# A change to a kernel

A Trainium2 kernel in raw Bass. Each change is traced through the code before it is run; then its result is given, and at the end why.

## The inputs

From the reference program:

~~~python
D_MODEL = 1024
BATCH = 1
SEQ = 512
DEPTH = 2
GRID_W = 64
CTX_LEN = 256
HEAD_DIM = 64
ROPE_BASE = 10000.0
EPS = 1e-6
NEG = -1e30
A_Q_HEADS = D_MODEL // (2 * HEAD_DIM)
A_KV_HEADS = 2
WINDOW = 128
BLOCK = 128
B_DV = 128
B_DK = 64
B_HEADS = D_MODEL // (2 * B_DV)
GATE_RANK = 16
GATE_TAU = 16.0
GLA_CHUNK = 64
C_HEADS = D_MODEL // HEAD_DIM
NA_ROWS = 8
NA_COLS = 16
NA_QCOLS = 16
NA_KCOLS = 32
D_FF = -(-8 * D_MODEL // (3 * 256)) * 256
A_Q = A_Q_HEADS * HEAD_DIM
A_KV = A_KV_HEADS * HEAD_DIM
B_QK = B_HEADS * B_DK
B_V = B_HEADS * B_DV
AB_SIZES = (A_Q, A_KV, A_KV, B_QK, B_QK, B_V, B_V, GATE_RANK, GATE_RANK)
AB_SPLITS = [int(s) for s in np.cumsum(AB_SIZES)[:-1]]
AB_IN = int(sum(AB_SIZES))
AB_OUT = A_Q + B_V
N_EVEN = (DEPTH + 1) // 2
N_ODD = DEPTH // 2
kernel_name = "hybrid_window_gla_natten_dit_block"
_drawn_inputs = setup_inputs
def setup_inputs(seed: int = 0) -> dict:
    key = jax.random.key(seed)
    ks = jax.random.split(key, 24)
    f32 = jnp.float32
    nrm = lambda k, shape, fan_in: jax.random.normal(k, shape, f32) * fan_in ** -0.5
    gain = lambda k, shape: 1.0 + 0.02 * jax.random.normal(k, shape, f32)
    return {
        "x": jax.random.normal(ks[0], (BATCH, SEQ, D_MODEL), f32),
        "c": jax.random.normal(ks[1], (BATCH, D_MODEL), f32),
        "ctx": jax.random.normal(ks[2], (BATCH, CTX_LEN, D_MODEL), f32),
        "c_ctx": jax.random.normal(ks[3], (D_MODEL,), f32),
        "w_mod": 0.5 * nrm(ks[4], (DEPTH, D_MODEL, 6 * D_MODEL), D_MODEL),
        "b_mod": 0.02 * jax.random.normal(ks[5], (DEPTH, 6 * D_MODEL), f32),
        "g_mix_pre": gain(ks[6], (DEPTH, D_MODEL)),
        "g_mix_post": gain(ks[7], (DEPTH, D_MODEL)),
        "g_ffn_pre": gain(ks[8], (DEPTH, D_MODEL)),
        "g_ffn_post": gain(ks[9], (DEPTH, D_MODEL)),
        "w_ffn_in": nrm(ks[10], (DEPTH, D_MODEL, 2 * D_FF), D_MODEL),
        "w_ffn_out": nrm(ks[11], (DEPTH, D_FF, D_MODEL), D_FF),
        "ab_w_in": nrm(ks[12], (N_EVEN, D_MODEL, AB_IN), D_MODEL),
        "ab_w_out": nrm(ks[13], (N_EVEN, AB_OUT, D_MODEL), AB_OUT),
        "a_sink": jax.random.normal(ks[14], (N_EVEN, A_Q_HEADS), f32),
        "gla_gate_f_w": nrm(ks[15], (N_EVEN, GATE_RANK, B_QK), GATE_RANK),
        "gla_gate_f_b": 0.1 * jax.random.normal(ks[16], (N_EVEN, B_QK), f32),
        "gla_gate_b_w": nrm(ks[17], (N_EVEN, GATE_RANK, B_QK), GATE_RANK),
        "gla_gate_b_b": 0.1 * jax.random.normal(ks[18], (N_EVEN, B_QK), f32),
        "gla_norm_g": gain(ks[19], (N_EVEN, B_V)),
        "na_w_in": nrm(ks[20], (N_ODD, D_MODEL, 3 * D_MODEL), D_MODEL),
        "na_w_out": nrm(ks[21], (N_ODD, D_MODEL, D_MODEL), D_MODEL),
        "na_rel_bias": 0.1 * jax.random.normal(ks[22], (N_ODD, C_HEADS, 2 * NA_ROWS - 1, 2 * NA_COLS - 1), f32),
    }
def setup_inputs(seed=0):
    import zlib
    import numpy as np
    out = dict(_drawn_inputs(seed))
    spreads = {}
    factors = {'g_mix_pre': 4.401,
     'g_mix_post': 7.03,
     'g_ffn_pre': 5.18,
     'g_ffn_post': 7.042,
     'a_sink': 64.0,
     'gla_gate_f_b': 5.285,
     'gla_gate_b_b': 6.475,
     'gla_norm_g': 8.0,
     'na_rel_bias': 8.0}
    for name, (base, spread) in spreads.items():
        noise = np.random.default_rng([zlib.crc32(name.encode()), seed]).standard_normal(out[name].shape)
        drawn = base * np.exp(spread * noise) if base else spread * noise
        out[name] = __import__('jax').numpy.asarray(drawn.astype(out[name].dtype))
    for name, factor in factors.items():
        out[name] = (out[name] * factor).astype(out[name].dtype)
    return out
~~~

## The kernel

This version passes the check below. Parts that the changes do not touch are left out, as marked.

~~~python
from contextlib import ExitStack
import numpy as np
import concourse.bass as bass
from concourse import mybir
F32, F32R, BF16 = mybir.dt.float32, mybir.dt.float32r, mybir.dt.bfloat16
ALU, ACT = mybir.AluOpType, mybir.ActivationFunctionType
AX = mybir.AxisListType.X
P = 128
D = 1024
KT = D // P
SEQ, CTX = 512, 256
LT, CT = SEQ // P, CTX // P
NT = LT + CT
TOK = SEQ + CTX
# ... lines 15 to 17 left out
AQ, AKV, BQK, BV, RANK = 512, 128, 256, 512, 16
C_AQ, C_AK, C_AV = 0, AQ, AQ + AKV
C_BQ = C_AV + AKV
C_BK = C_BQ + BQK
C_BV = C_BK + BQK
C_BO = C_BV + BV
AB_IN = C_BO + BV + 2 * RANK
CH = 64
GRID = 64
EPS = 1e-6
NEG = -1e30
SCALE = 0.125
RAW, RING = 3, 3
KEPT = RING
BIAS_ROW = 31
BIAS_HEAD = 15 * BIAS_ROW
BIAS_PAD = 16
# ... lines 35 to 41 stand in the diff
    nf = 16
    inv = (10000.0 ** (-np.arange(nf, dtype=np.float32) / nf)).astype(np.float32)
    t = np.arange(SEQ)
    ang = [(t // GRID).astype(np.float32)[None] * inv[:, None], (t % GRID).astype(np.float32)[None] * inv[:, None]]
    cos, sin = np.zeros((P, SEQ), np.float32), np.zeros((P, SEQ), np.float32)
    for p in range(P):
        a = ang[(p % 64) // 32][p % 16]
        cos[p] = np.cos(a)
# ... lines 50 to 56 left out
    for tile in range(LT):
        qc = 16 * tile + col(np.arange(P))
        cs = np.clip(qc - 8, 0, GRID - 16)[:, None]
        kc = np.concatenate([8 * first + col(np.arange(CH * n)) for first, n in near_runs(tile)])[None]
# ... lines 61 to 65 left out
def weight_units(a):
    units, start = [], {}
    def begin(name):
        start[name] = len(units)
    def fm(w, parts):
        src = w.rearrange("(k p) n -> p k n", p=P)
        units.append([("fm", at, width, src[:, :, c:c + width]) for at, c, width in parts])
    def tm(w, k, parts):
        units.append([("tm", at, width, w[k * P:(k + 1) * P, c:c + width]) for at, c, width in parts])
    def ffn_in(name, l, js):
        begin(name)
        for j in js:
            fm(a["w_ffn_in"][l], [(0, j * P, P)])
            fm(a["w_ffn_in"][l], [(0, DFF + j * P, P)])
    def rows(name, w, ks):
        begin(name)
        for k in ks:
            tm(w, k, [(0, 0, D)])
# ... lines 84 to 93 stand in the diff
    parts += [[(0, C_AQ + 64 * j, 64), (64, C_AQ + 64 * (j + 4), 64)] for j in range(4)]
    for part in parts:
        fm(w, part)
    w = a["ab_w_out"][0]
    for name, n in (("out0L", KT), ("out0C", KT - KEPT)):
        begin(name)
        for k in range(n):
            if k < 4:
                units.append([("top", 0, D, w[64 * k:64 * k + 64]), ("bottom", 0, D, w[64 * k + 256:64 * k + 320])])
            else:
                tm(w, k, [(0, 0, D)])
    for half in range(2):
        ffn_in(("fi0L", half), 0, range(FH * half, FH * half + FH))
        rows(("fo0L", half), a["w_ffn_out"][0], range(FH * half, FH * half + FH))
    ffn_in("fi0C", 0, range(FT))
    rows("fo0C", a["w_ffn_out"][0], range(FT))
# ... lines 110 to 114 left out
    for k in range(KT):
        tm(w, k, [(0, 2 * D, D)])
    begin("v1C")
    for k in range(KT - KEPT):
        tm(w, k, [(0, 2 * D, D)])
    rows("out1L", a["na_w_out"][0], range(KT))
    for half in range(2):
        ffn_in(("fi1L", half), 1, range(FH * half, FH * half + FH))
        rows(("fo1L", half), a["w_ffn_out"][1], range(FH * half, FH * half + FH))
    return units, start
# ... lines 125 to 127 left out
def projection_steps():
    rows = {(0, 0): 3, (0, 1): 3, (1, 0): 2, (1, 1): 2, (2, 0): 2, (2, 1): 2, (3, 0): 2}
    steps, m = {}, 3 * KT
    for at, n in rows.items():
        steps.setdefault(at, []).append(("rows", list(range(m, m + n))))
        m += n
    for at, names in {
            (0, 0): (("z", 2), ("z", 3), ("columns", 2)), (0, 1): (("z", 4), ("z", 5)),
            (1, 1): (("cum", 0), ("cum", 1), ("columns", 3)), (2, 0): (("cum", 2), ("cum", 3), ("cum", 4)),
            (2, 1): (("cum", 5), ("kt", 0), ("kt", 1)), (3, 0): (("kt", 2), ("kt", 3), ("kt", 4)),
            (3, 1): (("kt", 5), ("columns", 4)), (4, 0): (("ds", 0), ("ds", 1)), (4, 1): (("ds", 2), ("ds", 3)),
            (5, 0): (("ds", 4), ("ds", 5)), (5, 1): (("ds", 6), ("ds", 7)), (6, 0): (("ds", 8), ("ds", 9)),
# ... lines 140 to 148 left out
def late_rows():
# ... lines 150 to 154 left out
    steps["v0"] = list(range(2 * KT, 3 * KT))
# ... lines 156 to 168 left out
def key_runs(layer, t, x):
    if layer == 1:
        near, at = [], 2 * P * x
        for first, n in near_runs(t):
            near.append((at, CH * first, CH * n))
            at += CH * n
        return near + [(2 * P, SEQ, CTX)] if x == 0 else [(0, SEQ, CTX)] + near
    runs = []
    for at, u in enumerate(window_keys(t)):
# ... lines 178 to 181 left out
        else:
            runs.append((at * P, u * P, P))
    return runs
def build(nc, a, out):
    units, start = weight_units(a)
    late_steps, late_loads = late_rows()
    n_units = len(units)
    landed_value, count = [], [0] * RAW
    for u, parts in enumerate(units):
        count[u % RAW] += 16 * len(parts)
        landed_value.append(count[u % RAW])
    def unit_width(u):
        return sum(width for layout, _, width, _ in units[u] if layout != "bottom") * {"fm": KT, "four": 4}.get(units[u][0][0], 1)
    def sp(name):
        return start[name]
# ... lines 197 to 200 left out
    by_dve[sp("v0")] = True
    low_no = [sum(x == by_dve[u] for x in by_dve[:u]) for u in range(n_units)]
    with ExitStack() as ctx:
        def sb(name, shape, dt=F32, scope=ctx):
            return scope.enter_context(nc.sbuf_tensor(name, shape, dt))
# ... lines 206 to 216 left out
            sb("before", [P, D], scope=early)
            rel = sb("rel", [P, 2, 8, BIAS_RUN], scope=early)
            on1 = sb("on1", [P, 2 * P], scope=early)
        with ExitStack() as early:
            sb("before_r", [P, 5 * D], scope=early)
            r_tok = sb("r_tok", [P, NT, 2 * RANK], scope=early)
        gate_rows = nc.dram_tensor("gate_rows", (4, 2, D), F32).ap()
# ... lines 224 to 253 left out
        with ExitStack() as s1:
# ... lines 255 to 260 left out
            b_v = sb("b_v", [P, NT, BV], scope=s1)
# ... lines 262 to 264 left out
            r_t = sb("r_t", [33, TOK], scope=s1)
            gw = sb("gw", [33, 2 * BQK], scope=s1)
            a_k = sb("a_k", [P, TOK], scope=s1)
            a_v = sb("a_v", [P, NT, AKV], scope=s1)
# ... lines 269 to 299 left out
        PS = ctx.enter_context(nc.psum_tensor("ps", [P, 8, 512], F32))
        def ps(bank, lo, hi, p0=0, p1=P):
            return PS[p0:p1].rearrange("p b n -> p (b n)")[:, bank * 512 + lo:bank * 512 + hi]
# ... lines 303 to 308 left out
        gl_min, gl_av, r_out, r_turned, r_in, rope_in = map(sem, ("gl_min", "gl_av", "r_out", "r_turned", "r_in", "rope_in"))
# ... lines 310 to 321 left out
        (v_act, v_dve, fe_act, fe_dve, rope_m, rope_done, bo_done, fe1_act) = map(sem, (
            "v_act", "v_dve", "fe_act", "fe_dve", "rope_m", "rope_done", "bo_done", "fe1_act"))
# ... lines 324 to 336 left out
        TM = [("v0", 6), ("out0L", 4), ("out0C", 2), (("fo0L", 0), 4), (("fo0L", 1), 4), ("fo0C", 2), ("v1L", 4),
# ... lines 338 to 353 left out
            if i == tiles - 1:
                eng.wait_ge(w_used, sp(name) + k_units)
            else:
                eng.wait_ge(tm_done, base + i + 1)
        def slot_free(eng, u):
            for n, name in enumerate(("out0C", "v1C")):
                if sp(name) <= u < sp(name) + KEPT:
                    eng.wait_ge(w_again, n * KEPT + u - sp(name) + 1)
# ... lines 362 to 367 stand in the diff
            return (w_lo_dve if by_dve[s] else w_lo_done), low_no[s] + 1
        def gate_load(eng, j):
            eng.wait_ge(gate_out, 16 * (j + 1))
            if j == 1:
                eng.wait_ge(mod_summed, 6)
            if gb_after[j]:
                eng.wait_ge(post_n, gb_after[j])
            else:
                eng.wait_ge(gl_o, NT)
            rows, n = gate_rows[j], 2 if j < 2 else 1
            eng.dma_start(gate_b[:, 0:n], bass.AP(rows.tensor, rows.offset, [[0, P], [D, n], [1, D]]))\
# ... lines 379 to 428 left out
        def in0_rows(i, half):
            return [m for name, x in in0_steps.get((i, half), ()) if name == "rows" for m in x]
# ... lines 431 to 462 left out
        def turned(name, t, k, n):
            dst, src = full_of(name, t)[:, k, :], ps(pre_bank(name, n), k * P, (k + 1) * P)
            if name == "mix1" and t < LT:
                return (dst.rearrange("p (b r c) -> p r b c", b=8, c=8), src.rearrange("p (r b c) -> p r b c", b=8, c=8))
            return dst, src
        def rel_load(g, part=0):
            b, r = divmod(part, 8)
            p = 64 * b + 8 * r
            first = BIAS_PAD + (8 * g + 7) * BIAS_HEAD + (7 - r) * BIAS_ROW - 1 - 8 * b
            first = 2 * BIAS_PAD + 16 * BIAS_HEAD - 1 - (first + BIAS_RUN - 1)
            return rel[p:p + 8, g], bass.AP(a["rel_rev"].tensor, first, [[1, 8], [BIAS_HEAD, 8], [1, BIAS_RUN]])
# ... lines 474 to 515 left out
        def _(sync):
# ... lines 517 to 519 left out
            for name in ("g_mix_pre", "g_mix_post", "g_ffn_pre", "g_ffn_post", "gla_norm_g"):
                src = a[name].rearrange("l (r n) -> (l r) n", n=P)
                n = src.shape[0]
                sync.dma_start(par_rows[at:at + n, 1, :], src).then_inc(par_in, 16)
                at += n
            for src in (a["c"].rearrange("b (r n) -> (b r) n", n=P), a["c_ctx"].rearrange("(r n) -> r n", n=P)):
                sync.dma_start(par_rows[at:at + KT, 1, :], src).then_inc(par_in, 16)
# ... lines 527 to 530 left out
            for u, parts in enumerate(units):
                if u in (sp("v0") + 1, sp("v0") + 2):
                    first = KT + 4 * (u - sp("v0") - 1)
                    for m in range(first, first + 4):
                        mod_load(sync, m)
                if u == sp("v0") + RAW:
                    for dst, src in ((mask_in[:, 0:LT * 2 * P], a["k_near"]), (mask_in[:, LT * 2 * P:], a["k_window"]),
                                     (tri[:].rearrange("p a n -> p (a n)"), a["k_tri"])):
                        sync.dma_start(dst, src).then_inc(consts_in, 16)
                if u == sp("v0") + RAW + 2:
# ... lines 541 to 550 left out
                if u == sp("in0") + 11:
                    sync.wait_ge(gl_q, NT)
                    sync.wait_ge(gl_k, NT)
                    for dst, src in ((cos, a["k_cos"]), (sin, a["k_sin"])):
                        sync.dma_start(dst, src).then_inc(rope_in, 16)
# ... lines 556 to 560 left out
                for layout, at, width, src in parts:
# ... lines 562 to 569 left out
                    sync.dma_start(dst, src).then_inc(landed[u % RAW], 16)
# ... lines 571 to 575 left out
        def _(pool):
# ... lines 577 to 582 left out
            def feed(s):
                while fed[0] <= s:
                    if not by_dve[fed[0]]:
                        low_part(pool, fed[0])
                    fed[0] += 1
# ... lines 588 to 640 left out
            for p, (t, g, f) in enumerate(PAIRS[1]):
# ... lines 642 to 657 left out
                if p < 4:
                    if p == 0:
                        pool.wait_ge(pre_xs, PRE["mix1"] + NT)
                    pool.wait_ge(v_act, NT + LT)
                    u, rows = (2, 0, 3, 1)[p], slice(0, 64) if p % 2 == 0 else slice(64, P)
                    pool.wait_ge(at_b, 2 * (p + 1))
                    pool.tensor_copy(v_mix[rows, p // 2, :], c_v[rows, u, :]).then_inc(v_mixed, 1)
# ... lines 665 to 680 left out
        def _(act):
            fed = [0]
            junk_written = []
            def square(src, ssq, done, value, into=junk):
                if junk_written:
                    act.wait_ge(*junk_written.pop())
                act.activation(into[:, 0:src.shape[1]], src, ACT.Square, accum_out=ssq).then_inc(done, 1)
                junk_written.append((done, value))
            def feed(s):
                while fed[0] <= min(s, n_units - 1):
                    u = fed[0]
                    width = unit_width(u)
                    act.wait_ge(landed[u % RAW], landed_value[u])
                    slot_free(act, u)
                    act.activation(w_hi[:, u % RING, 0:width], w_raw[:, u % RAW, 0:width],
                                   ACT.Copy).then_inc(w_hi_done, 1)
                    fed[0] += 1
            def mod_copy(b):
# ... lines 699 to 704 left out
                act.activation(row_place(b), ps(mod_bank(b), 0, 256), ACT.Copy).then_inc(mod_copied, 1)
# ... lines 706 to 721 left out
            def pre_round(name, i, tiles):
# ... lines 723 to 725 left out
                act.activation(tile_of(h_hi, name, t), full_tile(name, t), ACT.Copy).then_inc(pre_hi, 1)
            def post_square(name, i, k_units=None):
                n = POST[name] + i
                if k_units is None:
                    act.wait_ge(post_y, n_y[name] + i + 1)
                    src = y_half[:, i, :]
                else:
                    wait_tm(act, tm_name[name], i, k_units)
                    src = ps(tm_bank(name, i), 0, D)
                square(src, ssq_post[:, n:n + 1], post_ssq, n + 1)
            def gate_store(j):
# ... lines 737 to 740 left out
                act.activation(tri[0:2 * KT, 0, :], ps(GATE_BANK[j], 0, P, 0, 2 * KT), ACT.Copy).then_inc(gate_copied, 1)
# ... lines 742 to 744 left out
            def ffn_in(name, n_js, width, hooks=None, in_front=None):
                s, f0 = sp(name), FI[name]
                for j in range(n_js):
# ... lines 748 to 758 left out
                    act.activation(hid_hi[:, j * width:(j + 1) * width], hid_f[:, f % 2, 0:width], ACT.Copy)\
# ... lines 760 to 765 left out
            def attention(layer, meanwhile):
                pairs, q0, c0 = PAIRS[layer], PAIR0[layer], CHUNK0[layer]
                prob = (prob0, prob1)[layer]
                def evacuate(p):
# ... lines 770 to 773 left out
                    act.activation(turned_probs(layer, p)[:, 0, 0:m], ps(4, 0, m), ACT.Copy).then_inc(at_ea, 1)
                    if s_cols(layer, p) > m:
                        act.wait_ge(at_t5, fifths(layer, p))
                        act.activation(turned_probs(layer, p)[:, :, m:m + P],
                                       ps(4, 0, 2 * P).rearrange("p (x n) -> p x n", x=2), ACT.Copy).then_inc(at_e5, 1)
# ... lines 779 to 786 left out
                def inverse_rows(c):
# ... lines 788 to 790 left out
                    act.activation(mixed_out(layer), ps(6 + (c0 + c) % 2, 2 * P, 4 * P), ACT.Copy).then_inc(at_rc, 1)
                def high(c):
                    t, g, f = pairs[2 * c]
                    src = mixed_out(layer).rearrange("p (f n) -> p f n", f=2)
                    act.wait_ge(at_on, c0 + c + 1)
                    if layer == 0:
                        act.activation(h_hi[:, f:f + 2, t * P:(t + 1) * P], src, ACT.Copy).then_inc(at_hi, 1)
                        return
                    for i in range(2):
                        dst, order = group_out(layer, t, g, f + i)
                        last = act.activation(dst(h_hi), order(src[:, i]), ACT.Copy)
# ... lines 802 to 821 left out
            act.dma_start(gw[0:RANK, 0:BQK], a["gla_gate_f_w"][0]).then_inc(gw_in, 16)
            act.dma_start(gw[RANK:2 * RANK, BQK:], a["gla_gate_b_w"][0]).then_inc(gw_in, 16)
            act.dma_start(gw[2 * RANK:, 0:BQK], a["gla_gate_f_b"]).then_inc(gw_in, 16)
            act.dma_start(gw[2 * RANK:, BQK:], a["gla_gate_b_b"]).then_inc(gw_in, 16)
# ... lines 826 to 829 left out
            def take_turned(i):
                act.wait_ge(pre_tr, i + 1)
                act.activation(x_t[:, 0:4, i * P:(i + 1) * P],
                               ps(pre_bank("mix0", i), 0, 4 * P).rearrange("p (k n) -> p k n", k=4),
                               ACT.Copy).then_inc(pre_half, 1)
# ... lines 835 to 840 left out
            feed(sp("v0"))
# ... lines 842 to 845 left out
            for k in range(KT):
                if k == KT // 2:
                    mod_copy(1)
                if k in (0, KT // 2):
                    act.wait_ge(mod_done, 1 if k == 0 else 2)
                    act.wait_ge(*(mod_half, 1) if k == 0 else (mod_der, 1))
                for lc, cols in enumerate((slice(0, SEQ), slice(SEQ, TOK))):
                    last = act.activation(h_hi[:, k, cols], x_t[:, k, cols], ACT.Identity,
                                          bias=mod_col[:, 0, lc, k:k + 1], scale=pre_a[:, 0, lc, k:k + 1])
                last.then_inc(*(x_hi, 1) if k < KT - 1 else (pre_hi, NT))
                if k in (1, 3):
                    feed(sp("v0") + 1 + k // 2)
# ... lines 858 to 864 stand in the diff
                lat, con = ps(2 * (i % 2), 0, SEQ), ps(2 * (i % 2) + 1, 0, CTX)
                if i >= 8:
                    dst = a_k if i == 8 else a_q[:, i - 9]
                    act.activation(dst[:, SEQ:], con, ACT.Copy).then_inc(fe_act, 1)
                    return
                if i < 2:
                    dst, fn, scale = b_k[:, i], ACT.Copy, 1.0
                    if i == 0:
                        act.wait_ge(masks_done, 1)
                elif i < 4:
                    dst, fn, scale = b_q[:, i - 2], ACT.Copy, SCALE
# ... lines 876 to 879 left out
            def gla_decay(n):
                t = GLA_TILES[n]
                act.wait_ge(gl_cum, n + 1)
                src = ps((4, 5, 4, 5, 6, 4)[n], 0, 512).rearrange("p (m n) -> p m n", m=4)
                act.activation(qg[:, :, t * P:(t + 1) * P], src, ACT.Exp, scale=1.0 / 16).then_inc(gl_eq, 1)
                act.activation(kg[:, :, t * P:(t + 1) * P], src, ACT.Exp, scale=-1.0 / 16).then_inc(gl_ek, 1)
# ... lines 886 to 952 left out
            ffn_in("fi0C", FT, CTX, hooks, in_front)
# ... lines 954 to 959 left out
            for i in range(16):
# ... lines 961 to 969 left out
                if i < KT:
                    act.activation(c_q[:, i, :], ps(bank, 0, SEQ), ACT.Copy, scale=SCALE).then_inc(fe1_act, 1)
# ... lines 972 to 976 left out
                else:
                    act.activation(c_k[:, i - KT, 0:SEQ], ps(bank, 0, SEQ), ACT.Copy)
                    act.activation(c_k[:, i - KT, SEQ:], ps(bank + 1, 0, CTX), ACT.Copy).then_inc(fe1_act, 1)
            def layer1_values(name, tiles, n):
                for i, t in enumerate(tiles):
                    wait_tm(act, name, i, n)
                    act.activation(c_v[:, t, :], ps(tm_bank(name, i), 0, D), ACT.Copy).then_inc(v_act, 1)
# ... lines 984 to 1014 left out
        def _(dve):
# ... lines 1016 to 1046 left out
            def post_norm(name, i, t, k_units=None):
                n, lc = POST[name] + i, int(t >= LT)
                src = ps(tm_bank(name, i), 0, D) if k_units else y_half[:, i, :]
# ... lines 1050 to 1068 left out
            def modulation(b):
# ... lines 1070 to 1073 left out
                rows = ps(column_bank(b), 0, 256).rearrange("p (j g v) -> p v g j", j=2, g=4)[:, 0:2]
# ... lines 1075 to 1104 left out
            def feed(s):
                while fed[0] <= s:
                    if by_dve[fed[0]]:
                        low_part(dve, fed[0])
                    fed[0] += 1
# ... lines 1110 to 1128 left out
            def attention(layer):
# ... lines 1130 to 1188 left out
                def low(c):
                    t, g, f = pairs[2 * c]
                    src = mixed_out(layer).rearrange("p (f n) -> p f n", f=2)
                    dve.wait_ge(at_hi, c0 + c + 1)
                    if layer == 0:
                        cols = slice(t * P, (t + 1) * P)
                        dve.tensor_tensor(h_lo[:, f:f + 2, cols], src, h_hi[:, f:f + 2, cols].bitcast(F32),
                                          ALU.subtract).then_inc(at_lo, 1)
                        return
                    for i in range(2):
                        dst, order = group_out(layer, t, g, f + i)
                        last = dve.tensor_tensor(dst(h_lo), order(src[:, i]), dst(h_hi).bitcast(F32), ALU.subtract)
# ... lines 1201 to 1216 left out
            dve.memset(r_t[32:33, :], 1.0)
# ... lines 1218 to 1232 left out
            feed(sp("v0"))
            def modulation_half(h):
                dve.wait_ge(mod_turned, h + 1)
                rows = ps(column_bank(h), 0, 256).rearrange("p (j g v) -> p v g j", j=2, g=4)[:, 0:2]
                for b in range(2):
# ... lines 1238 to 1240 left out
                    last = dve.tensor_tensor(mod_col[:, b, :, cols].rearrange("p v (g j) -> p v g j", j=2),
                                             rows[:, :, 2 * b:2 * b + 2], bias.rearrange("p v (g j) -> p v g j", j=2), ALU.add)
# ... lines 1243 to 1249 left out
            def modulate(k):
                if k >= 2:
                    dve.wait_ge(x_lo, k - 1)
                for lc, cols in enumerate((slice(0, SEQ), slice(SEQ, TOK))):
# ... lines 1254 to 1272 left out
                if k == 1:
                    modulated_low(0)
                if k < KT:
                    modulate(k)
                if k > 1 and k != KT // 2:
                    modulated_low(k - 1)
            dve.wait_ge(consts_in, 16 * 3)
            dve.tensor_copy(window_b[:], mask_in[:, LT * 2 * P:])
# ... lines 1281 to 1294 stand in the diff
                dve.tensor_scalar(kg_t[:, n, :], z, 0.0, None, ALU.min).then_inc(gl_min, 1)
                dve.wait_ge(gl_min, n + 1)
                dve.scalar_tensor_tensor(la[:, n, :], kg_t[:, n, :], 2.0, z, ALU.mult, ALU.subtract)\
                    .then_inc(gl_abs, 1)
            def gla_keys(n):
                t = GLA_TILES[n]
                cols = slice(t * P, (t + 1) * P)
                dve.wait_ge(gl_eq, n + 1)
# ... lines 1303 to 1313 left out
            def gla_state(i):
# ... lines 1315 to 1326 left out
                for d, chunk in enumerate((f_order[i], b_order[i])):
# ... lines 1328 to 1446 left out
            ffn_in("fi0C", FT, CTX, hooks)
# ... lines 1448 to 1481 left out
        def _(pe):
            readers = {}
            def claim(*banks):
                for b in banks:
                    for s, v in readers.pop(b, ()):
                        pe.wait_ge(s, v)
            def read_by(banks, *who):
                for b in banks:
                    readers[b] = who
# ... lines 1491 to 1570 left out
            def modulation_rows(todo):
                for m in todo:
# ... lines 1573 to 1582 left out
                    if k == KT - 1:
                        read_by((bank,), (mod_copied, b + 1))
            def modulation_sum(b):
                bank = mod_bank(b)
                claim(bank)
                pe.wait_ge(small_done, 4)
                pe.wait_ge(mod_acc, sums_done(KT * (b + 1) - 1))
                for lane in range(lanes(b)):
                    for g in range(4):
                        mm = pe.matmul(ps(bank, 0, 256, 32 * g, 32 * g + 32), one_hot[:, 1 - lane:33 - lane],
                                       sum_place(b, lane)[:, 256 * g:256 * g + 256], start=lane == 0,
                                       stop=lane == lanes(b) - 1, skip_group_check=True)
                mm.then_inc(mod_summed, 1)
                read_by((bank,), (mod_copied, b + 1))
            def modulation_columns(b):
                bank = column_bank(b)
                claim(bank)
# ... lines 1600 to 1603 left out
                read_by((bank,), (mod_done, b + 1))
            def pre_turn(name, tiles):
                for i in tiles:
                    n = PRE[name] + i
                    b = pre_bank(name, n)
                    claim(b, b + 1)
# ... lines 1610 to 1613 left out
                    read_by((b, b + 1), (pre_full, n + 1), (pre_half, n + 1))
            def gate_turn(j):
                bank = GATE_BANK[j]
                claim(bank)
# ... lines 1618 to 1620 left out
                read_by((bank,), (gate_copied, j + 1))
            def ffn_in(name, n_js, col0, width, hooks=None, halves=None):
                s, f0 = sp(name), FI[name]
                for j in range(n_js):
                    f = f0 + j
                    if j == 0 and halves:
                        for half in range(2):
                            pe.wait_ge(pre_lo, PRE[halves] + (half + 1) * LT // 2)
                            for up in range(2):
                                bank = 2 * (f % 2) + up
                                if half == 0:
                                    claim(bank)
                                at, n = half * width // 2, width // 2
                                fm_unit(s + up, [(ps(bank, at, at + n), col0 + at, n)], half == 1)
                                read_by((bank,), (ff_full, f + 1) if up else (ff_silu, f + 1))
                        continue
                    for up in range(2):
                        bank = 2 * (f % 2) + up
                        claim(bank)
                        fm_unit(s + 2 * j + up, [(ps(bank, 0, width), col0, width)])
                        read_by((bank,), (ff_full, f + 1) if up else (ff_silu, f + 1))
                    if hooks and j in hooks:
                        hooks[j]()
            def ffn_out(name, fi, n_units, tiles, width, base, tail=0):
                f0 = FI[fi]
                hid = {"hi": hid_hi, "lo": hid_lo}
# ... lines 1647 to 1650 left out
            def attention(layer, start):
                pairs, q0, c0 = PAIRS[layer], PAIR0[layer], CHUNK0[layer]
                prob = (prob0, prob1)[layer]
                def scores(p):
# ... lines 1655 to 1657 left out
                    claim(*banks[0], *banks[1])
# ... lines 1659 to 1661 left out
                    for i in range(len(runs[0])):
                        for x in range(2):
                            rows = slice(64 * x, 64 * x + 64)
                            if layer == 0:
                                q, kk = a_q[rows, f, t * P:(t + 1) * P], a_k[rows]
                            else:
                                q, kk = c_q[rows, 4 * g + f, t * P:(t + 1) * P], c_k[rows, 4 * g + f]
# ... lines 1669 to 1673 left out
                    for x in range(2):
                        read_by(banks[x], (at_r, 2 * (q0 + p) + x + 1))
# ... lines 1676 to 1681 left out
                def turns(p):
                    n = s_cols(layer, p) // P
                    for x in range(2):
                        pe.wait_ge(at_p, 2 * (q0 + p) + x + 1)
                        claim(4 + x)
# ... lines 1687 to 1689 left out
                    read_by((4,), (at_ea, q0 + p + 1))
                    read_by((5,), (at_eb, q0 + p + 1))
                    if n > 4:
                        claim(4)
# ... lines 1694 to 1696 left out
                        read_by((4,), (at_e5, fifths(layer, p)))
                def value_tile(p, x, j):
                    t, g, f = pairs[p]
                    if layer == 0:
                        return a_v[:, window_keys(t)[j], 64 * x:64 * x + 64]
# ... lines 1702 to 1706 left out
                def values(p):
                    t, g, f = pairs[p]
                    bank, at = 6 + (c0 + p // 2) % 2, P * (p % 2)
                    if p % 2 == 0:
                        claim(bank)
# ... lines 1712 to 1725 left out
                def norms(c):
# ... lines 1727 to 1735 left out
                    read_by((bank,), (at_on, c0 + c + 1))
# ... lines 1737 to 1752 left out
            read_by((6, 7), (par_done, 1))
# ... lines 1754 to 1761 left out
            claim(7)
            keep_busy(7, 3)
            modulation_columns(0)
            keep_busy(7, 8)
            def v0_part(k, unit, at, width, first, done, place):
                pe.wait_ge(*(x_lo, k + 1) if k < KT - 1 else (pre_lo, NT))
                split_ready(unit)
                w = {"hi": w_hi[:, unit % RING], "lo": w_lo[:, unit % RING]}
                for t in range(NT):
                    if first and k == 0:
# ... lines 1772 to 1804 stand in the diff
                if n == 0:
                    pe.wait_ge(gw_in, 64)
                    pe.wait_ge(r_in, 1)
                pe.matmul(ps(bank, 0, 512), r_t[:, t * P:(t + 1) * P], gw[:], start=True, stop=True).then_inc(gl_z, 1)
                read_by((bank,), (gl_abs, n + 1))
            def gla_cum(n):
                bank = (4, 5, 4, 5, 6, 4)[n]
                claim(bank)
# ... lines 1813 to 1817 left out
                read_by((bank,), (gl_ek, n + 1))
            def gla_keys(n):
                bank, t = (5, 6, 4, 5, 6, 4)[n], GLA_TILES[n]
                claim(bank)
# ... lines 1822 to 1825 left out
                read_by((bank,), (gl_ktc, n + 1))
            def gla_change(i):
                claim(4 + i % 2, 6 + i % 2)
                if i == 0:
                    pe.wait_ge(gl_ktc, NT)
                for hh in range(2):
                    for m in range(4):
                        bank = 4 + 2 * (m // 2) + i % 2
                        chunk = (f_order, b_order)[m // 2][i]
                        t, rows = chunk // 2, slice(64 * (chunk % 2), 64 * (chunk % 2) + 64)
                        head = 2 * (m % 2) + hh
                        mm = pe.matmul(ps(bank, (m % 2) * P, (m % 2 + 1) * P, 64 * hh, 64 * hh + 64),
                                       kg_t[rows, t, m * P + 64 * hh:m * P + 64 * hh + 64],
                                       b_v[rows, t, head * P:(head + 1) * P], start=True, stop=True)
                mm.then_inc(gl_ds, 1)
                read_by((4 + i % 2, 6 + i % 2), (gl_u, i + 1))
            def gla_scores(t):
                claim(4, 5)
# ... lines 1844 to 1846 left out
                for d in range(2):
                    for h in range(4):
                        m, rows = 2 * d + h // 2, slice(64 * (h % 2), 64 * (h % 2) + 64)
                        mm = pe.matmul(ps(4 + h % 2, (2 * d + h // 2) * P, (2 * d + h // 2 + 1) * P), kg[rows, m, cols],
                                       qg[rows, m, cols], start=True, stop=True)
                mm.then_inc(gl_att, 1)
                read_by((4, 5), (gl_ways, t + 1))
            def gla_out(t):
                claim(6, 7)
# ... lines 1856 to 1858 left out
                for h in range(4):
                    mm = pe.matmul(ps(6 + h % 2, (h // 2) * P, (h // 2 + 1) * P),
                                   att_m[:, 0, h * P:(h + 1) * P], b_v[:, t, h * P:(h + 1) * P],
                                   start=h < 2, stop=False, skip_group_check=True)
                mm.then_inc(gl_av, 1)
                for d in range(2):
                    for half in range(2):
                        chunk = 2 * t + half
                        i = (f_order, b_order)[d].index(chunk)
                        for h in range(4) if i else ():
                            m, rows = 2 * d + h // 2, slice(64 * (h % 2), 64 * (h % 2) + 64)
                            mm = pe.matmul(ps(6 + h % 2, (h // 2) * P, (h // 2 + 1) * P, 64 * half, 64 * half + 64),
                                           qg[rows, m, chunk * CH:(chunk + 1) * CH], state[rows, i - 1, m, :],
                                           start=False, stop=d == 1, skip_group_check=True)
                mm.then_inc(gl_o, 1)
                read_by((6, 7), (gl_on, t + 1))
            def gla_turn(t):
                pe.wait_ge(gl_on, t + 1)
                claim(4)
# ... lines 1878 to 1880 left out
                read_by((4,), (gl_full, t + 1))
            gla = {"z": gla_z, "cum": gla_cum, "kt": gla_keys, "ds": gla_change, "scores": gla_scores, "out": gla_out,
                   "turn": gla_turn, "rows": modulation_rows, "columns": modulation_columns}
# ... lines 1884 to 1888 left out
            for i in range(13):
                bl = 2 * (i % 2)
                claim(bl, bl + 1)
                fm_unit(sp("in0") + i, [(ps(bl, 0, SEQ), 0, SEQ), (ps(bl + 1, 0, CTX), SEQ, CTX)],
                        middle=lambda: in0_step(i, 0))
                read_by((bl, bl + 1), (fe_act, i + 1), *([(fe_dve, i - 7)] if i >= 8 else []))
                in0_step(i, 1)
            gate_turn(0)
            claim(7)
            keep_busy(7, 6)
            attention(0, lambda first: first())
# ... lines 1900 to 1904 left out
            for i in range(LT):
                b = tm_bank("out0L", i)
                read_by((b, b + 1), (post_n, POST["out0L"] + i + 1))
            tm_product("out0C", KT - KEPT, h_act, C_TILES, two_halves("out0C"), before=lambda i: claim(4 + 2 * i, 5 + 2 * i),
                       after=lambda k: pre_turn("ffn0L", [OUT0_TURNS[k]]) if k in OUT0_TURNS else None, kept="out0L")
            for i in range(CT):
                read_by((4 + 2 * i, 5 + 2 * i), (post_n, POST["out0C"] + i + 1))
            ffn_in(("fi0L", 0), FH, 0, SEQ, {1: lambda: pre_turn("ffn0C", range(CT)),
                                             7: lambda: modulation_sum(5), 8: lambda: modulation_columns(5),
                                             9: lambda: gate_turn(1), 10: lambda: modulation_sum(6)},
                   "ffn0L")
            ffn_out(("fo0L", 0), ("fi0L", 0), FH, L_TILES, SEQ, 0, tail=2)
            for i in range(LT):
                b = tm_bank(("fo0L", 0), i)
                read_by((b, b + 1), (half_done, i + 1))
            ffn_in(("fi0L", 1), FH, 0, SEQ, {0: lambda: modulation_columns(6), 1: lambda: modulation_sum(7),
                                             2: lambda: modulation_columns(7), 3: lambda: modulation_sum(8),
                                             4: lambda: modulation_columns(8), 5: lambda: gate_turn(2),
                                             6: lambda: modulation_sum(9), 7: lambda: modulation_columns(9),
                                             10: lambda: modulation_sum(10)})
            ffn_out(("fo0L", 1), ("fi0L", 1), FH, L_TILES, SEQ, 0, tail=2)
            for i in range(LT):
                b = tm_bank(("fo0L", 1), i)
                read_by((b, b + 1), (post_y, i + 1))
            hooks = {2: lambda: modulation_columns(10)}
            hooks |= {9 + 3 * i: (lambda i=i: pre_turn("mix1", [i])) for i in range(LT)}
            ffn_in("fi0C", FT, SEQ, CTX, hooks)
            ffn_out("fo0C", "fi0C", FT, C_TILES, CTX, LT)
            for i in range(CT):
                read_by((2 * i, 2 * i + 1), (post_n, POST["fo0C"] + i + 1))
            pe.wait_ge(pre_lo, PRE["mix1"] + LT)
            for i in range(16):
                bank = qk_bank(i)
                if i < KT:
                    claim(bank)
                    outs = [(ps(bank, 0, SEQ), 0, SEQ)]
                else:
                    claim(bank, bank + 1)
                    pe.wait_ge(pre_lo, PRE["mix1"] + NT)
                    outs = [(ps(bank, 0, SEQ), 0, SEQ), (ps(bank + 1, 0, CTX), SEQ, CTX)]
                fm_unit(sp("qk1") + i, outs)
                read_by((bank,) if i < KT else (bank, bank + 1), (fe1_act, i + 1))
# ... lines 1947 to 1949 left out
            for i in range(LT):
                b = tm_bank("v1L", i)
                read_by((b, b + 1), (v_act, NT + i + 1))
            pe.wait_ge(fe1_act, 16)
            def context_values(first_scores):
                tm_product("v1C", KT - KEPT, h_act, C_TILES, two_halves("v1C"), before=claim_tile("v1C"),
                           after=lambda k: first_scores() if k == 5 else None, kept="v1L")
                for i in range(CT):
                    read_by((4 + 2 * i, 5 + 2 * i), (v_act, NT + LT + i + 1))
            attention(1, context_values)
            def out1_between(i, k):
                if (i, k) == (LT - 1, KT - RING):
                    read_by((0, 1), (post_n, POST["out1L"] + 1))
# ... lines 1963 to 1966 left out
            for i in range(1, LT):
                read_by((2 * i, 2 * i + 1), (post_n, POST["out1L"] + i + 1))
            for i in range(1, LT):
                claim(2 * i, 2 * i + 1)
                keep_busy(2 * i, 5)
                pre_turn("ffn1L", [i])
            ffn_in(("fi1L", 0), FH, 0, SEQ, {6: lambda: modulation_sum(11), 7: lambda: modulation_columns(11),
                                             8: lambda: gate_turn(3)}, "ffn1L")
            ffn_out(("fo1L", 0), ("fi1L", 0), FH, L_TILES, SEQ, 0, tail=2)
            for i in range(LT):
                b = tm_bank(("fo1L", 0), i)
                read_by((b, b + 1), (half_done, LT + i + 1))
# ... lines 1979 to 1996 left out
~~~

## The check

Each version is built for the chip and then run in the instruction-level simulator with its race detector on. The run must end, and the outputs must be finite and agree with the reference within bounds. A version can fail by a data race, a semaphore race, a deadlock, NaN or inf, wrong values, a read of memory that it has not written, or a refusal by the build. The simulator fills memory that was never written with NaN and refuses most reads of bytes that still belong to an earlier tile.

## Change 1, to the kernel above

~~~diff
--- before.py
+++ after.py
@@ -35,7 +35,9 @@
 BIAS_RUN = 7 * BIAS_ROW + 48
 L_TILES, C_TILES = list(range(LT)), list(range(LT, NT))
 UNIT = 1024
-VR = AKV + 2 * RANK
+V1 = 432
+V2 = BV - V1
+VR = V2 + AKV + 2 * RANK
 def near_runs(t):
     return {0: [(0, 4)], LT - 1: [(2 * t, 2), (2 * t - 2, 2)]}.get(t, [(2 * t, 3), (2 * t - 1, 1)])
 def constants():
@@ -84,10 +86,10 @@
     w = a["ab_w_in"][0]
     begin("v0")
     for k in range(0, KT, 2):
-        units.append([("tm", BV * i, BV, w[(k + i) * P:(k + i + 1) * P, C_BV:C_BV + BV]) for i in range(2)])
+        units.append([("tm", V1 * i, V1, w[(k + i) * P:(k + i + 1) * P, C_BV:C_BV + V1]) for i in range(2)])
     for k in range(0, KT, 4):
         src = w[k * P:(k + 4) * P].rearrange("(k p) n -> p k n", p=P)
-        units.append([("four", at, n, src[:, :, c:c + n]) for at, c, n in ((0, C_AV, AKV), (AKV, AB_IN - 2 * RANK, 2 * RANK))])
+        units.append([("four", at, n, src[:, :, c:c + n]) for at, c, n in ((0, C_BV + V1, V2), (V2, C_AV, AKV), (V2 + AKV, AB_IN - 2 * RANK, 2 * RANK))])
     begin("in0")
     parts = [[(0, c + j * P, P)] for c, n in ((C_BK, 2), (C_BQ, 2), (C_BO, 4)) for j in range(n)]
     parts += [[(0, C_AK, P)]]
@@ -362,6 +364,7 @@
                     return
             if u >= RING:
                 eng.wait_ge(w_used, u - RING + 1)
+        V0_BANKS = (6, 7, 2)
         def qk_bank(i):
             return 6 + i if i < 2 else 2 * (i % 2)
         def low_ready(s):
@@ -858,7 +861,7 @@
             feed(sp("in0") + 1)
             for t in range(NT):
                 act.wait_ge(*(tm_done, t + 1) if t < NT - 1 else (w_used, sp("v0") + KT // 2))
-                act.activation(b_v[:, t, :], ps(t, 0, BV), ACT.Copy).then_inc(v_act, 1)
+                act.activation(b_v[:, t, 0:V1], ps(t, 0, V1), ACT.Copy).then_inc(v_act, 1)
             mod_copy(2)
             def in0_unit(i):
                 act.wait_ge(w_used, sp("in0") + i + 1)
@@ -1281,14 +1284,15 @@
             dve.tensor_copy(near_b[:].rearrange("p t n -> p (t n)"), mask_in[:, 0:LT * 2 * P]).then_inc(masks_done, 1)
             add_rows("v0")
             dve.wait_ge(w_used, sp("v0") + KT // 2 + 2)
-            rows = [ps(6 + b, 0, 3 * VR).rearrange("p (t n) -> p t n", t=3) for b in range(2)]
-            for b in range(2):
-                dve.tensor_copy(r_tok[:, 3 * b:3 * b + 3, :], rows[b][:, :, AKV:VR]).then_inc(r_out, 1)
-            for b in range(2):
-                dve.tensor_copy(a_v[:, 3 * b:3 * b + 3, :], rows[b][:, :, 0:AKV]).then_inc(v_dve, 1)
+            rows = [ps(bank, 0, 2 * VR).rearrange("p (t n) -> p t n", t=2) for bank in V0_BANKS]
+            for b in range(3):
+                dve.tensor_copy(r_tok[:, 2 * b:2 * b + 2, :], rows[b][:, :, V2 + AKV:VR]).then_inc(r_out, 1)
             dve.wait_ge(r_turned, 1)
-            dve.tensor_copy(r_t[0:32, 0:SEQ], ps(6, 0, SEQ, 0, 32))
-            dve.tensor_copy(r_t[0:32, SEQ:], ps(2, 0, CTX, 0, 32)).then_inc(r_in, 1)
+            dve.tensor_copy(r_t[0:32, 0:SEQ], ps(0, 0, SEQ, 0, 32))
+            dve.tensor_copy(r_t[0:32, SEQ:], ps(1, 0, CTX, 0, 32)).then_inc(r_in, 1)
+            for b in range(3):
+                dve.tensor_copy(b_v[:, 2 * b:2 * b + 2, V1:], rows[b][:, :, 0:V2])
+                dve.tensor_copy(a_v[:, 2 * b:2 * b + 2, :], rows[b][:, :, V2:V2 + AKV]).then_inc(v_dve, 1)
             def gla_z(n):
                 z = ps(4 + n % 2, 0, 512)
                 dve.wait_ge(gl_z, n + 1)
@@ -1772,33 +1776,34 @@
                         claim(t)
                     for x, y in (("hi", "hi"), ("hi", "lo"), ("lo", "hi")):
                         mm = pe.matmul(place(t), h_act(x, k, t), w[y][:, at:at + width],
-                                       start=k == 0 and (x, y) == ("hi", "hi") and (first or t in (0, 3)),
+                                       start=k == 0 and (x, y) == ("hi", "hi") and (first or t % 2 == 0),
                                        stop=k == KT - 1 and x == "lo", skip_group_check=True)
                     if first and k == KT - 1 and t < NT - 1:
                         mm.then_inc(tm_done, 1)
                 if done:
                     mm.then_inc(w_used, 1)
             for k in range(KT):
-                v0_part(k, sp("v0") + k // 2, BV * (k % 2), BV, True, k % 2 == 1, lambda t: ps(t, 0, BV))
+                v0_part(k, sp("v0") + k // 2, V1 * (k % 2), V1, True, k % 2 == 1, lambda t: ps(t, 0, V1))
                 if k < 2:
                     modulation_rows(range(KT + 4 * k, KT + 4 * k + 4))
                 if k == 2:
                     modulation_columns(1)
-            claim(6, 7)
+            for t in range(NT):
+                read_by((t,), (v_act, t + 1))
+            claim(*V0_BANKS)
             for k in range(KT):
                 v0_part(k, sp("v0") + KT // 2 + k // 4, VR * (k % 4), VR, False, k % 4 == 3,
-                        lambda t: ps(6 + t // 3, t % 3 * VR, (t % 3 + 1) * VR))
+                        lambda t: ps(V0_BANKS[t // 2], t % 2 * VR, (t % 2 + 1) * VR))
+            for i, bank in enumerate(V0_BANKS):
+                read_by((bank,), (v_dve, i + 1))
+            modulation_sum(2)
+            pe.wait_ge(r_out, 3)
+            claim(0, 1)
             for t in range(NT):
-                read_by((t,), (v_act, t + 1))
-            read_by((6, 7), (v_dve, 2))
-            modulation_sum(2)
-            pe.wait_ge(r_out, 2)
-            claim(2, 6)
-            for t in range(NT):
-                mm = pe.matmul(ps(*(6, t * P, (t + 1) * P) if t < LT else (2, (t - LT) * P, (t - LT + 1) * P), 0, 32),
+                mm = pe.matmul(ps(*(0, t * P, (t + 1) * P) if t < LT else (1, (t - LT) * P, (t - LT + 1) * P), 0, 32),
                                r_tok[:, t, :], ident[:], start=True, stop=True)
             mm.then_inc(r_turned, 1)
-            read_by((2, 6), (r_in, 1))
+            read_by((0, 1), (r_in, 1))
             def gla_z(n):
                 bank, t = 4 + n % 2, GLA_TILES[n]
                 claim(bank)
~~~

### Trace

1. The hunks in order.
 - Constants: `V1 = 432`, `V2 = 80`, `VR = 80 + 128 + 32 = 240` (was 160).
 - `weight_units`: the first four v0 units hold two k rows of width 432; the last two "four" units get three parts (80, 128, 32 columns) instead of two.
 - `V0_BANKS = (6, 7, 2)` is added.
 - ACT: `b_v[:, t, 0:V1]` is copied from bank t, `v_act` + 1.
 - DVE: `r_tok` copies come from three banks, `r_out` reaches 3. `r_t` is read from banks 0 and 1. Then `b_v[:, :, V1:]` and `a_v` are copied, `v_dve` reaches 3.
 - PE: new start rule `t % 2 == 0`, the `v_act` readers are recorded earlier, `claim(*V0_BANKS)`, turns go into banks 0 and 1, new `read_by` records.

2. Widths. A first-kind unit is 2 * 432 = 864 columns. A "four" unit has `unit_width` (80 + 128 + 32) * 4 = 960, at most `UNIT = 1024`. The destination code for "four" (lines 562 to 569) is left out. With the old parts at 0 and `AKV`, and the PE reading `VR * (k % 4)`, it must use a row stride, either `VR` or a sum of widths; both give 240 now. The offsets 0, 80, 208 with widths 80, 128, 32 tile 240 exactly. Sources: `C_BV + 432` for 80 columns ends at `C_BV + 512`; `C_AV` for 128; `AB_IN - 32` for 32. All are right.

3. Does the semaphore count follow? `count[u % RAW] += 16 * len(parts)` uses the three parts, and each DMA increments `landed[u % RAW]` by 16. `landed_value` is computed from the same list. It closes.

4. PSUM fit. Two tiles of 240 fp32 make 480 columns, within 512. Tile t goes to bank `V0_BANKS[t // 2]` at 0 or 240: t = 0, 1 in bank 6, t = 2, 3 in bank 7, t = 4, 5 in bank 2. Bank t for t = 0..5 at 432 columns is within one bank.

5. Start flags. At k = 0, hi/hi, t = 0 clears bank 6; t = 1 has start False, its bits are clear, and it overwrites columns 240 to 479. The same holds for t = 2, 3 and 4, 5. The Trainium skill's PSUM page says that only the first matmul in a shared bank clears and later groups in disjoint columns overwrite. Each start comes before the pair's odd tile. For the first phase `first` is True, so every t starts its own bank. Correct.

6. Does bank 2 get claimed before its old data is read? `read_by((t,), (v_act, t + 1))` for t in 0..5 comes before `claim(6, 7, 2)`. Claim of 2 waits `v_act >= 3`. ACT raises it after `tm_done >= 3`, which the PE raises at k = 7 for t = 2, already issued in the first phase. ACT for t = 5 waits `(w_used, sp("v0") + 4)`, raised by the last matmul of unit 3. No cycle, since ACT tiles 0 to 2 need nothing from the later units: before that loop stand `feed(sp("in0") + 1)` calls.

7. That feed is a suspicion: does ACT's `feed(sp("in0") + 1)` stand in front of the v0 copies and wait on PE progress that now waits on ACT? v0 has 6 units, so `sp("in0") = sp("v0") + 6`, and feed reaches unit v0 + 7. `slot_free` ends with `if u >= RING: eng.wait_ge(w_used, u - RING + 1)`. With `RING = 3`, taking sp("v0") = s, u = s + 7 waits `w_used >= s + 5`. That means unit s + 4 is finished, which is the first "four" unit, k = 0 to 3 of the second phase.

8. The units of the second phase come after `claim(*V0_BANKS)`, which waits `v_act >= 3` for bank 2. Before the change `claim(6, 7)` needed only modulation readers, and the `v_act` records came after the second phase. Now the PE stands at `v_act >= 3` before any matmul of unit s + 4. ACT must finish its feed first.

9. The value of s matters: v0 begins first, so `start["v0"] = 0` and `w_used` counts units from there. For u = 7: `wait_ge(w_used, 5)`. The PE raises `w_used` once per finished unit; after the first phase (k = 7) it is 4. The fifth comes from `v0_part(3, ...)` in the second phase, behind the claim. Units 5 and 6 need 3 and 4, which are reachable.

10. Is there a way out? The slot rule could return early for some u: `for n, name in enumerate(("out0C", "v1C"))` returns only for units of those names, far from 7. The printed `feed` loops `while fed[0] <= min(s, n_units - 1)`, so `feed(sp("in0") + 1)` with sp("in0") = 6 covers u = 7. In `weight_units`, begin("v0") appends 4 + 2 = 6 units, then begin("in0") follows immediately, so 6 is right provided nothing is begun before v0. Lines of that function between `rows` and `w = a["ab_w_in"][0]` show no unit; a constant offset would shift both sides equally anyway. ACT executes its queue in order, so the `v_act` copies stand behind the wait on `w_used`.

11. The cycle: ACT waits `w_used >= 5` in the feed of unit 7 before its first `b_v` copy. The PE waits `v_act >= 3` in `claim(6, 7, 2)` before the first matmul of unit 4, and `w_used` stands at 4. Could `claim` place no wait? It pops `readers[2]`, which holds `(v_act, 3)`, and emits `pe.wait_ge(s, v)`. No other engine raises `v_act`; in the printed code all its increments are ACT's copies. The cycle holds on every schedule.

12. The remaining places. DVE copies `r_tok` after `w_used >= sp("v0") + 6`; columns 208:240 are right. `claim(0, 1)` takes `v_act` 1 and 2 for the turns. `modulation_sum(2)` uses `mod_bank(2)`, whose number is left out; its claim would take any recorded reader. DVE's `b_v[:, :, V1:]` and ACT's `b_v[:, :, 0:V1]` are disjoint. `b_v` is read in `gla_change`, after `gl_ktc >= NT`; DVE raises that counter later in DVE order than the `b_v` copies, so the new writes are covered. Reads of `rows[b]` in banks 6, 7, 2 after `r_turned` are protected by `(v_dve, i + 1)`.

13. Weighing. The arithmetic, the start flags and the new `b_v` columns hold. The new claim on bank 2 puts ACT's evacuation ahead of unit 4, while ACT first feeds unit 7, which needs unit 4 finished. That stops PE and ACT on every schedule, before any output. The forecast is a hang.

Verdict before the run: it deadlocks (chance of passing: 4 in 100).

### Result

The version deadlocked.

~~~text
DeadlockException: Deadlock detected!
simulate(): machine quiescent with 24 timeline(s) still parked — deadlock:
  core 0 I-1002: parked on SemWait { wait: SyncWait { sync_type: semaphore, id: 141, ant_name: Some("w_hi_done"), wait_mode: sem_ge_imm, wait_value: Some(8), wait_reg: None }, receive_overhead_ns: 8 }
  core 0 I-156: parked on SemWait { wait: SyncWait { sync_type: semaphore, id: 141, ant_name: Some("w_hi_done"), wait_mode: sem_ge_imm, wait_value: Some(8), wait_reg: None }, receive_overhead_ns: 0 }
  core 0 I-2108: parked on SemWait { wait: SyncWait { sync_type: semaphore, id: 143, ant_name: Some("w_used"), wait_mode: sem_ge_imm, wait_value: Some(5), wait_reg: None }, receive_overhead_ns: 8 }
  core 0 I-4601: parked on SemWait { wait: SyncWait { sync_type: semaphore, id: 143, ant_name: Some("w_used"), wait_mode: sem_ge_imm, wait_value: Some(6), wait_reg: None }, receive_overhead_ns: 7 }
[cut]
~~~

## Trying a fix

Step 11 found it: I-2108 is ACT's feed at `w_used` 5, I-4601 DVE at 6; `w_hi_done` 8 needs unit 7; the wait on `v_act` is cut. Possibly the same slip, if the left-out `mod_bank(2)` is 6, 7 or 2: `modulation_sum(2)` would then claim a `v_dve` bank before the turns that DVE awaits.

~~~diff
--- before.py
+++ after.py
@@ -859,8 +859,9 @@
                 if k in (1, 3):
                     feed(sp("v0") + 1 + k // 2)
-            feed(sp("in0") + 1)
+            feed(sp("in0"))
             for t in range(NT):
                 act.wait_ge(*(tm_done, t + 1) if t < NT - 1 else (w_used, sp("v0") + KT // 2))
                 act.activation(b_v[:, t, 0:V1], ps(t, 0, V1), ACT.Copy).then_inc(v_act, 1)
+            feed(sp("in0") + 1)
             mod_copy(2)
             def in0_unit(i):
@@ -1797,5 +1798,4 @@
             for i, bank in enumerate(V0_BANKS):
                 read_by((bank,), (v_dve, i + 1))
-            modulation_sum(2)
             pe.wait_ge(r_out, 3)
             claim(0, 1)
@@ -1805,4 +1805,5 @@
             mm.then_inc(r_turned, 1)
             read_by((0, 1), (r_in, 1))
+            modulation_sum(2)
             def gla_z(n):
                 bank, t = 4 + n % 2, GLA_TILES[n]
~~~

Unit 6 needs only `w_used` 4, which the first phase supplies, so ACT reaches its copies and unit 7 follows them. The number from `mod_bank(2)` is left out; behind the turns, its claim cannot hold up `r_turned`, whichever bank it is. ACT's `mod_copy(2)` still follows the feed. Remaining risks are the left-out "four" layout and the storage that the new DVE writes to `b_v` may share. Both look moderate, so passing is likelier than not. Chance of passing: 77 in 100.

The patched version passed the check.

The run agrees with the split feed: the fourth increment of `w_used`, for which unit 6 waits, stands in front of the claim on the matrix engine's queue, so this half cures the cycle; the patched version was not run on a chip. Moving `modulation_sum(2)` rests on a guess at the left-out `mod_bank`, and no run tested it alone. Those matmuls lose their place ahead of the `r_out` wait. That is needed only if the bank is 6, 7 or 2, whose recorded `v_dve` counts DVE now raises behind its wait for `r_turned`. All three-bank packing stays.

## Why change 1 failed

Each engine meets its waits in queue order, so an increment cannot come before the waits in front of it on the same queue have passed.

The original kernel claimed only banks 6 and 7 before the second phase and recorded the `v_act` readers after it, so unit 4 needed no copy. The Trainium skill's page on debugging hangs names unsatisfiable semaphore waits as a cause, so a chip would hang too (not run).

The trace in hindsight. The forecast of a hang was right, and steps 8 to 11 decided it.

Step 6 is false where it says "No cycle, since ACT tiles 0 to 2 need nothing from the later units". The copies stand behind a feed that needs unit 4 finished. Steps 7 to 11 correct this.

Step 2 rested on left-out lines for the row stride of "four". Step 12 left the bank of `modulation_sum(2)` open and placed the `gl_ktc` increment later in DVE order than the `b_v` copies, though the incrementing line is left out. The deadlock settles none of the value or `b_v` checks, though the patched version passed with those lines unchanged. It does not show that `modulation_sum(2)` had to move.

To carry over. When a change makes one engine wait for another's increment, as the wider PSUM claim does here, list every wait in front of that increment on its own queue. Work out with numbers whether any of them, such as a ring-slot wait in a weight feed, needs work issued behind the new wait, directly or through a third engine.
